# A change to a kernel

A Trainium2 kernel in raw Bass. Each change is traced through the code before it is run; then its result is given, and at the end why.

## The inputs

From the reference program:

~~~python
D_MODEL = 1024
BATCH = 1
SEQ = 512
DEPTH = 1
HEAD_DIM = 64
N_HEADS = D_MODEL // HEAD_DIM
N_HEADS_A = N_HEADS // 2
N_HEADS_B = N_HEADS - N_HEADS_A
DILATED_CONFIGS = ((128, 1), (512, 4), (2048, 16))
BLOCK = 128
KV_RANK = D_MODEL // 8
IDX_HEADS = 8
IDX_DIM = 64
IDX_SCALE = (IDX_HEADS * IDX_DIM) ** -0.5
TOPK_MAX = 256
D_FF = -(-8 * D_MODEL // (3 * 256)) * 256
EPS = 1e-6
SPLITS = (N_HEADS_A * HEAD_DIM, N_HEADS_A * HEAD_DIM, N_HEADS_A * HEAD_DIM,
          N_HEADS_B * HEAD_DIM, KV_RANK,
          IDX_HEADS * IDX_DIM, IDX_DIM, IDX_HEADS)
D_IN = sum(SPLITS)
D_MIX = 2 * D_MODEL
D_CONV = D_MIX // 2
D_LRU = D_MIX - D_CONV
CONV_GROUPS = 8
LRU_HEADS = 8
LRU_HEAD_DIM = D_LRU // LRU_HEADS
CONV_KERNEL = 31
SHORT_CONV = 4
LRU_C = 8.0
D_IN_2 = 3 * D_CONV + 2 * D_LRU
_drawn_inputs = setup_inputs
def setup_inputs(seed=0):
    out = dict(first_inputs(seed))
    for name, value in second_inputs(seed + 1).items():
        if name != "x":
            out[name + "_2"] = value
    return out
def setup_inputs(seed=0):
    import zlib
    import numpy as np
    out = dict(_drawn_inputs(seed))
    spreads = {}
    factors = {'b_ada': 3.321,
     'g_attn': 3.475,
     'kv_norm_g': 8.0,
     'g_ffn': 8.0,
     'dw_b_2': 6.475,
     'cln_g_2': 3.789,
     'cln_b_2': 8.0,
     'pw2_b_2': 7.011,
     'br_2': 46.048,
     'bi_2': 8.0}
    for name, (base, spread) in spreads.items():
        noise = np.random.default_rng([zlib.crc32(name.encode()), seed]).standard_normal(out[name].shape)
        drawn = base * np.exp(spread * noise) if base else spread * noise
        out[name] = __import__('jax').numpy.asarray(drawn.astype(out[name].dtype))
    for name, factor in factors.items():
        out[name] = (out[name] * factor).astype(out[name].dtype)
    return out
~~~

## The kernel

This version passes the check below. Parts that the changes do not touch are left out, as marked.

~~~python
from contextlib import ExitStack
import concourse.bass as bass
from concourse import mybir
F32 = mybir.dt.float32
F32R = mybir.dt.float32r
ALU = mybir.AluOpType
ACT = mybir.ActivationFunctionType
P = 128
T = 512
TT = T // P
D = 1024
KD = D // P
D_FF = 2816
# ... lines 14 to 17 left out
EPS = 1e-6
BIG = 1.0e30
NCOL = 256
CONV = 31
SHORT = 4
PADV, PADL = CONV - 1, SHORT - 1
# ... lines 24 to 26 left out
N_IN = len(W_IN_COLS)
C_OUT = N_IN
C_GU = C_OUT + 4
C_DOWN = C_GU + 2 * (D_FF // NCOL)
# ... lines 31 to 71 left out
ADA_ORD = {c: n for n, c in enumerate(list(range(ADA_FIRST, ADA_OUT)) + list(range(ADA_LOOP, ADA_DOWN)) + ADA_LATE)}
ADA_DVE = ADA_ORD[ADA_LOOP]
ADA_ACC = [o % 4 if o < ADA_ORD[ADA_ATT] else o % 2 for o in range(ADA_DVE)]
ADA_ITEMS = KD
ADA_TILE = 6
# ... lines 77 to 83 stand in the diff
TAPS_V, TAPS_LX, TAPS_BEFORE = 31, 16, 26
TAPS_A, TAPS_B = (10, 10, 10, 10), (10, 10, 10, 18)
VECS = [("b_ada", 48), ("mod_b_2", 24), ("g_attn", 8), ("g_ffn", 8), ("g_final", 8), ("norm_g_2", 8),
        ("final_g_2", 8), ("cln_g_2", 8), ("cln_b_2", 8), ("pw2_b_2", 8), ("sc_b_2", 8), ("dw_b_2", 8),
        ("br_2", 8), ("bi_2", 8), ("lam_2", 8), ("sc_w_2", 32), ("pad", 48), ("dw_w_2", 248)]
VROW = {}
_at = 0
for _name, _n in VECS:
    VROW[_name] = _at
# ... lines 93 to 95 left out
def build(nc, a, out):
    with ExitStack() as ctx:
        offset = [nc.sbuf_base + (-nc.sbuf_base) % 64]
        def fixed(name, shape, dt=F32, at=None):
            n = 4
            for s in shape[1:]:
                n *= s
            if at is None:
                at = offset[0]
                offset[0] += (n + 63) // 64 * 64
                assert offset[0] <= nc.sbuf_usable_end, (name, offset[0])
            return nc.alloc_sbuf_tensor_at(name, shape, dt, offset=at), at
        def sem(name):
            return ctx.enter_context(nc.semaphore(name))
        xT, _ = fixed("xT", [P, KD, T])
# ... lines 111 to 115 left out
        tmp = [fixed(f"tmp{b}", [P, T])[0] for b in range(4)]
        rstd, _ = fixed("rstd", [P, T])
        ident, _ = fixed("ident_sb", [P, P])
        ones, _ = fixed("ones", [P, P])
        vcol, _ = fixed("vcol", [P, 512])
        mod, _ = fixed("mod", [P, 72])
# ... lines 122 to 131 stand in the diff
        expinv, at_expinv = fixed("expinv", [P, 64])
        nothing, _ = fixed("nothing", [P, 8], at=at_expinv)
        ckv_ss, _ = fixed("ckv_ss", [P, 3, TT])
        region = offset[0]
        dist, _ = fixed("dist_sb", [P, T])
        maskA, _ = fixed("maskA_sb", [P, T])
        causal, _ = fixed("causal_sb", [P, 2, P])
# ... lines 139 to 146 left out
        x_nat, _ = fixed("x_nat", [P, TT, D], at=at_qa)
# ... lines 148 to 157 left out
        ckvT, _ = fixed("ckvT", [P, T])
        wuk, _ = fixed("wuk", [P, 4, P])
# ... lines 160 to 167 left out
        kvg, _ = fixed("kvg", [P, P])
        for b, at in enumerate((at_va, at_ka, at_qb, at_qi, at_score, at_ki, at_probsT[0], at_qa), start=2):
            ada_bufs.append(fixed(f"ada_stage{b}", [P, KD, NCOL], at=at)[0])
        ada_stage = [ada_bufs[b] for b in ADA_BUF]
        x_sq, _ = fixed("x_squared", [P, TT, D], at=at_lo)
        ada_row = [ada_acc[o % 2][:, o // 2 % 2, :] for o in range(4)]
        wiT, _ = fixed("wiT", [P, T], at=at_comb[0])
        vrow, _ = fixed("vrow", [P, 4, P], at=at_wuv)
        offset[0] = region
        ff_hi, _ = fixed("ff_hi", [P, KF, T], F32R)
        ff_lo, _ = fixed("ff_lo", [P, KF, T], F32R)
        ada2_stage, _ = fixed("ada2_stage", [P, KD, NCOL])
        ada2_acc, _ = fixed("ada2_acc", [P, NCOL])
# ... lines 181 to 185 left out
        conv, at_conv = fixed("conv", [P, KD, T])
        lgate, at_lgate = fixed("lgate", [P, KD, T])
        cgate, _ = fixed("cgate", [P, KD, T])
        wr, _ = fixed("wr_sb", [P, 8, P])
        wi, _ = fixed("wi2_sb", [P, 8, P])
        decay = [fixed(f"decay{m}", [P, T])[0] for m in range(2)]
        hidden = [fixed("hidden0", [P, T])[0], rstd]
        lru_hi, _ = fixed("lru_hi", [P, KD, T], F32R, at=at_lgate)
        lru_lo, _ = fixed("lru_lo", [P, KD, PADL + 1 + T], F32R, at=at_l)
        ln_hi, _ = fixed("ln_hi", [P, KD, T], F32R, at=at_v)
        ln_lo, _ = fixed("ln_lo", [P, KD, T], F32R, at=at_conv)
        o_nat, _ = fixed("o_nat", [P, TT, D], at=at_v)
        psum = ctx.enter_context(nc.psum_tensor("bank", [P, 8, 512], F32))
        bank = [psum[:, b, :] for b in range(8)]
        def col(name, j):
            c = VROW[name] + j
            return vcol[:, c:c + 1]
        def modc(j):
            return mod[:, j:j + 1]
        SH1, SC1, GA1, SH2, SC2, GA2, SH3, SC3, GA3 = (KD * j for j in range(9))
# ... lines 206 to 225 left out
        s_adamm = sem("ada_acc_used")
        s_mod = sem("mod_ready")
        s_set = sem("dve_set")
# ... lines 229 to 238 left out
        s_sq = sem("squares_ready")
        s_sqused = sem("squares_used")
# ... lines 241 to 251 stand in the diff
        s_u = sem("scaled_ready")
        s_ahi = sem("act_hi_ready")
# ... lines 254 to 291 left out
        s_x1 = sem("first_block_done")
# ... lines 293 to 313 left out
        s_mean = sem("mean_sum")
        s_mu = sem("mean_ready")
        s_cen = sem("centred")
# ... lines 317 to 339 left out
        def _(sp):
# ... lines 341 to 349 left out
            def ada_dma(c):
# ... lines 351 to 359 left out
                src = w.rearrange("(p t) c -> p t c", t=KD)[:, :, j * NCOL:(j + 1) * NCOL]
# ... lines 361 to 443 left out
            for s in range(2 * TT):
                half, t = divmod(s, TT)
                cols = slice(half * D // 2, (half + 1) * D // 2)
# ... lines 447 to 450 left out
        def _(pool):
# ... lines 452 to 508 left out
            for p in range(KD // 2):
# ... lines 510 to 515 left out
                for k in (2 * p, 2 * p + 1):
                    pool.wait_ge(s_lhi, k + 1)
                    nc.gpsimd.tensor_tensor(lru_lo[:, k, 0:T], hidden[k % 2][:], lru_hi[:, k, :].bitcast(F32),
                                            ALU.subtract).then_inc(s_llo, 1)
# ... lines 520 to 523 left out
        def _(pe):
# ... lines 525 to 528 left out
            def tile(dst, b, cols, n_k, rhs_hi, rhs_lo, first=True, last=True, wait=None, halfway=None):
# ... lines 530 to 539 left out
            def abreast(tiles, j, ks=range(KD)):
                for k in ks:
                    normed_parts(j, k)
                    for dst, b, cols, ready in tiles:
                        wh, wl = w_hi[b][:, k, cols], w_lo[b][:, k, cols]
                        pe.matmul(dst, wh, act_hi[:, k, :], start=(k == 0), stop=False)
                        pe.matmul(dst, wh, act_lo[:, k, :], start=False, stop=False)
                        mm = pe.matmul(dst, wl, act_hi[:, k, :], start=False, stop=(k == KD - 1))
                        if k == KD - 1:
                            mm.then_inc(ready, 1)
            def tile_tokens(dst, b, cols, t, wait=None):
                ts = slice(t * P, (t + 1) * P)
                for k in range(KD):
# ... lines 553 to 555 left out
                    pe.matmul(dst, ah, w_hi[b][:, k, cols], start=(k == 0), stop=False)
                    pe.matmul(dst, ah, w_lo[b][:, k, cols], start=False, stop=False)
# ... lines 558 to 584 stand in the diff
                for m in range(2):
                    for s in range(2):
                        mm = pe.matmul(bank[7][:, 2 * c + m:2 * c + m + 1],
                                       ada_acc[ADA_ACC[o]][:, s, m * P:(m + 1) * P], ones[:, 0:1], start=(s == 0), stop=(s == 1))
                mm.then_inc(s_adamm, 1)
            def late_products(b):
                c = ADA_LATE[b]
                pe.wait_ge(s_adaacc, ADA_ORD[c] + 1)
                for m in range(2):
                    q = 2 * (c - ADA_OUT) + m
                    for s in range(2):
                        mm = pe.matmul(bank[5][:, q:q + 1], late_acc(b)[:, s, m * P:(m + 1) * P], ones[:, 0:1],
# ... lines 597 to 620 left out
            pe.wait_ge(s_set, SETS)
# ... lines 622 to 680 left out
            for n in range(N_IN):
# ... lines 682 to 686 left out
                if n == 0:
                    chunk_ready(1)
                    dst = [acc_bank()[:] for _ in range(4)]
# ... lines 690 to 698 left out
                elif n >= 9:
                    for tp in range(2):
                        dst = acc_bank()
# ... lines 702 to 798 left out
            def first_out(k):
                if k == 0:
                    pe.wait_ge(s_qlT, NH)
                    pe.wait_ge(s_lo, C_OUT + 1)
                b, cols = C_OUT % 2, slice(0, P)
# ... lines 804 to 827 left out
            for t in range(1, KD):
                n = C_OUT + t // 2
# ... lines 830 to 832 left out
                    pe.wait_ge(s_res, t - 3)
                tile(bank[(t + 2) % 4][:], n % 2, slice((t % 2) * P, (t % 2 + 1) * P), KD, hi, lo).then_inc((s_racc, s_wused)[t % 2], 1)
# ... lines 835 to 842 stand in the diff
                for m in range(2):
                    mm = pe.matmul(bank[5][:, bass.ds(j * 2 + (2 * (ADA_LOOP - ADA_OUT) + m), 1)],
                                   ada2_acc[:, m * P:(m + 1) * P], ones[:, 0:1], start=True, stop=True)
# ... lines 846 to 863 left out
            for m2 in range(KD // 2):
                for g, (k0, kn) in enumerate(((0, 8), (8, 8), (16, 6))):
                    n = C_DOWN + 3 * m2 + g
# ... lines 867 to 876 left out
                        elif g == 2:
                            mm.then_inc(s_racc, 1)
# ... lines 879 to 886 stand in the diff
            abreast([(bank[0][:], b0, low, s_i2acc), (bank[1][:], b0, high, s_wused), (bank[2][:], b1, low, s_i2acc)], 2)
            tile(bank[3][:], b1, high, KD, hi, lo).then_inc(s_wused, 1)
# ... lines 889 to 916 left out
            def residual_tile(n0, t, rhs_hi, rhs_lo, free, ready):
# ... lines 918 to 921 left out
                tile(bank[t % 4][:], n % 2, slice((t % 2) * P, (t % 2 + 1) * P), KD, rhs_hi, rhs_lo,
                     wait=ready if t == 0 else None).then_inc((s_racc, s_wused)[t % 2], 1)
# ... lines 924 to 926 left out
            for t in range(KD):
                residual_tile(C_LRU, t, lambda k: lru_hi[:, k, :], lambda k: lru_lo[:, k, 0:T],
                              lambda t: pe.wait_ge(*((s_gate, 3 * KD - 3 + t) if t < 4 else (s_res, 2 * KD + t - 3))),
                              lru_ready)
                if t == MEAN_AFTER:
# ... lines 932 to 942 stand in the diff
                    b = (C_PW2 + q) % 2
                    pe.wait_ge(s_lo, j * 2 + (C_PW2 + q + 1))
# ... lines 945 to 949 left out
                             wait=(lambda k: pe.wait_ge(s_lnlo, k + 1)) if (q, m) == (0, 0) else None).then_inc((s_pacc, s_wused)[m], 1)
            for t in range(KD):
# ... lines 952 to 959 stand in the diff
                if t == 0:
                    pe.wait_ge(s_xf, (half + 1) * KD // 2)
                if s >= 4:
                    pe.wait_ge(s_on, s - 3)
                for q in range(4):
                    k = 4 * half + q
                    mm = pe.transpose(bank[s % 4][:, q * P:(q + 1) * P], xT[:, k, t * P:(t + 1) * P], ident[:])
                mm.then_inc(s_ot, 1)
        @block.scalar
        def _(act):
            def hi_part(n, b, half):
# ... lines 971 to 973 left out
                nc.scalar.activation(w_hi[b][:], w_stage[b][:], ACT.Copy).then_inc(s_hi, 1)
# ... lines 975 to 977 left out
            act.wait_ge(s_set, SETS)
            nc.scalar.activation(nothing[:, 4:5], eps[:, 0:1], ACT.Sqrt)
            act.wait_ge(s_vt, 1)
            nc.scalar.activation(vcol[:, 0:208], bank[6][:, 0:208], ACT.Copy).then_inc(s_vcol, 1)
            nc.scalar.activation(vcol[:, 256:504], bank[6][:, 256:504], ACT.Copy).then_inc(s_vcol, 1)
            for t in range(0, TT, 2):
                act.wait_ge(s_x[t], 16)
                nc.scalar.activation(x_sq[:, t, :], x_nat[:, t, :], ACT.Square, accum_out=cols[:, 7, t:t + 1]).then_inc(s_xsq, 1)
            act.wait_ge(s_xsq, TT // 2)
            act.wait_ge(s_xsqo, TT // 2)
            nc.scalar.activation(cols[:, 0, :], cols[:, 7, :], ACT.Sqrt, bias=eps[:, 0:1], scale=1.0 / D).then_inc(s_sd, 1)
            for k in range(0, KD, 2):
# ... lines 990 to 1015 stand in the diff
                splits[0] += 1
                for k in range(KD):
                    act.wait_ge(s_u, KD * j + k + 1)
                    nc.scalar.activation(act_hi[:, k, :], tmp[k % 2][:], ACT.Identity, bias=modc(shift + k)).then_inc(s_ahi, 1)
# ... lines 1020 to 1022 left out
            for j in range(len(ADA_PAIRS)):
                for o in (2 * j, 2 * j + 1):
# ... lines 1025 to 1027 left out
                    nc.scalar.activation(ada_row[o % 4], bank[5 + o % 2][:, 0:NCOL], ACT.Copy).then_inc(s_rowsb, 1)
                act.wait_ge(s_mod1, 2 * j + 2)
                for k in (2 * j, 2 * j + 1):
                    act.wait_ge(s_u, k + 1)
                    nc.scalar.activation(act_hi[:, k, :], tmp[k % 2][:], ACT.Identity, bias=modc(SH1 + k)).then_inc(s_ahi, 1)
# ... lines 1033 to 1110 left out
            def exponentials(s, n):
# ... lines 1112 to 1114 left out
                nc.scalar.activation(probs[s % 4][:, 0:n], tmp[s % 2][:, 0:n], ACT.Exp, bias=negmax[:, s:s + 1],
                                     scale=-1.0, accum_out=expsum[:, s:s + 1]).then_inc(s_exp, 1)
            def turned(v):
# ... lines 1118 to 1120 left out
                if kind == "A":
                    if v >= 2:
                        act.wait_ge(s_pv, through(v - 2))
                    nc.scalar.activation(pairT[v % 2][:, :, 0:i + 1, :].rearrange("p m k q -> p m (k q)"),
                                         psum[:, A_TURN[0]:A_TURN[1] + 1, 0:n], ACT.Copy).then_inc(s_pt, 2)
                else:
                    s = item(v)
                    act.wait_ge(s_pv, s - 2)
                    nc.scalar.activation(probsT[s % 3][:, 0:i + 1, :].rearrange("p k q -> p (k q)"),
                                         bank[B_TURN[s % 2]][:, 0:n], ACT.Copy).then_inc(s_pt, 1)
            qlat_copy(0)
            for tick in range(N_U + 10):
# ... lines 1133 to 1139 left out
                if 0 <= tick - 4 < N_A and UNITS[tick - 4][2] == TT - 1:
                    g = UNITS[tick - 4][1]
                    act.wait_ge(s_pv, through(tick - 4))
                    nc.scalar.activation(act_hi[:, g, :], bank[A_OUT[g % 2]][:], ACT.Copy).then_inc(s_mhi, 1)
                if N_A <= tick - 6 < N_U and UNITS[tick - 6][2] == TT - 1:
# ... lines 1145 to 1148 left out
                    nc.scalar.activation(olat[h % 2][:], bank[B_OUT[h % 2]][:], ACT.Copy).then_inc(s_oh, 1)
                if N_A <= tick - 9 < N_U and UNITS[tick - 9][2] == TT - 1:
# ... lines 1151 to 1153 left out
                    nc.scalar.activation(act_hi[half, 4 + h // 2, :], bank[3][half, :], ACT.Copy).then_inc(s_mhi, 1)
            def after(n):
# ... lines 1156 to 1165 stand in the diff
            nc.scalar.activation(nothing[:, 4:5], eps[:, 0:1], ACT.Silu).then_inc(s_silu, 2)
            with act.Fori(0, KF // 2) as j:
# ... lines 1168 to 1174 left out
            lam = vcol[:, VROW["lam_2"]:VROW["lam_2"] + KD]
            nc.scalar.activation(lam_t[:, 0, :], lam, ACT.Abs).then_inc(s_lama, 1)
            act.wait_ge(s_lama, 1)
            nc.scalar.activation(lam_t[:, 1, :], lam_t[:, 0, :], ACT.Exp, scale=-1.0).then_inc(s_lama, 1)
            act.wait_ge(s_lama, 2)
            act.wait_ge(s_lam, 2)
# ... lines 1181 to 1189 stand in the diff
            act.wait_ge(s_alo, 3 * KD)
            with act.Fori(0, KD // 2) as j:
# ... lines 1192 to 1198 left out
            def lru_gates(p):
                for k in (2 * p, 2 * p + 1):
# ... lines 1201 to 1204 left out
                    nc.scalar.activation(decay[m][:], bank[GATE_BANK[0]][:], ACT.Sigmoid, bias=col("br_2", k)).then_inc(s_r, 1)
                    act.wait_ge(s_gmm, 2 * k + 2)
                    nc.scalar.activation(tmp[2 + m][:], bank[GATE_BANK[1]][:], ACT.Sigmoid, bias=col("bi_2", k)).then_inc(s_i, 1)
                for k in (2 * p, 2 * p + 1):
                    act.wait_ge(s_r, k + 1)
                    nc.scalar.activation(l_pad[:, k, 0:T], decay[k % 2][:], ACT.Tanh, scale=lam_t[:, 5, k:k + 1]).then_inc(s_th, 1)
                for k in (2 * p, 2 * p + 1):
                    act.wait_ge(s_th, k + 1)
                    nc.scalar.activation(decay[k % 2][:], decay[k % 2][:], ACT.Exp, scale=lam_t[:, 4, k:k + 1]).then_inc(s_a, 1)
                for k in (2 * p, 2 * p + 1):
# ... lines 1215 to 1217 left out
                    nc.scalar.activation(hidden[k % 2][:], decay[k % 2][:], ACT.Square).then_inc(s_aa, 1)
            def lru_mult(p):
                for k in (2 * p, 2 * p + 1):
                    act.wait_ge(s_m, k + 1)
                    nc.scalar.activation(l_pad[:, k, 0:T], l_pad[:, k, 0:T], ACT.Sqrt).then_inc(s_mt, 1)
            def lru_high(p):
                for k in (2 * p, 2 * p + 1):
                    act.wait_ge(s_y, k + 1)
                    nc.scalar.activation(lru_hi[:, k, :], hidden[k % 2][:], ACT.Copy).then_inc(s_lhi, 1)
            act.wait_ge(s_lam, LAM_STEPS)
            for slot in range(KD, C_LRU - C_IN2):
                n = C_IN2 + slot
                dst, func, lead = ((l_pad, ACT.Copy, PADL), (lgate, ACT.Silu, 0), (cgate, ACT.Silu, 0))[(slot - KD) // 4]
# ... lines 1231 to 1243 left out
                chunk[0] += 1
                hi_part(n + 2, n % 2, (n + 2) // 2)
# ... lines 1246 to 1252 stand in the diff
                while chunk[0] < C_LRU + (VAR_AFTER + 1) // 2:
                    next_chunk()
            squares(lambda k: act.wait_ge(s_cen, k + 1), conv, between=chunks_to_var)
            for k in range(KD):
# ... lines 1257 to 1261 left out
                nc.scalar.activation(tmp[2 + k % 2][:], tmp[k % 2][:], ACT.Silu, bias=col("cln_b_2", k)).then_inc(s_lns, 1)
            while chunk[0] < C_OUT2:
                next_chunk()
            def last_tile(k):
                if k % 2:
                    after(C_OUT2 + k // 2)
                act.wait_ge(s_res, 3 * KD + k + 1)
            squares(last_tile)
            for s in range(2 * TT):
                half, t = divmod(s, TT)
                act.wait_ge(s_ot, s + 1)
                nc.scalar.activation(o_nat[:, t, half * 512:(half + 1) * 512], bank[s % 4][:], ACT.Copy).then_inc(s_on, 1)
# ... lines 1274 to 1280 stand in the diff
            for r in range(0, P, 32):
                dve.memset(fourths[r:r + 1, :], 1.0).then_inc(s_set, 1)
            dve.memset(bank[5][:, 0:NCOL], 0.0).then_inc(s_set, 1)
            assert SETS == 8
            dve.wait_ge(s_set, SETS)
            dve.wait_ge(s_vcol, 2)
            dve.memset(bank[6][:, 0:NCOL], 0.0).then_inc(s_vcol, 1)
            for t in range(1, TT, 2):
                dve.wait_ge(s_x[t], 16)
                V.tensor_tensor_reduce(x_sq[:, t, :], x_nat[:, t, :], x_nat[:, t, :], 1.0, 0.0,
                                       ALU.mult, ALU.add, cols[:, 7, t:t + 1]).then_inc(s_xsqo, 1)
            steps = [0]
            def ada_step(c, t):
# ... lines 1294 to 1302 left out
                src, w = (ada_stage[c] if late is None else late_stage[late])[:, t, :], c_act[:, 0 if c < ADA1 else 1, t:t + 1]
                part = bank[6][:, (t % 2) * NCOL:(t % 2 + 1) * NCOL]
                if t == KD - 2 and late is None:
# ... lines 1306 to 1308 left out
                if t < 2:
                    i = V.tensor_scalar(part, src, w, None, ALU.mult)
                else:
                    dve.wait_ge(s_adastep, steps[0] - 1)
                    i = V.scalar_tensor_tensor(part if t < KD - 2 else acc[:, t % 2, :], src, w, part, ALU.mult, ALU.add)
                i.then_inc(s_adaacc if t == KD - 1 else s_adastep, 1)
                steps[0] += t < KD - 1
            dve.wait_ge(s_cact, 1)
# ... lines 1317 to 1333 stand in the diff
                i.then_inc(s_colstep, 1)
                dve.wait_ge(s_colstep, links[0])
# ... lines 1336 to 1359 stand in the diff
                splits[0] += 1
                for k in range(KD + 1):
                    if k < KD:
                        if k >= 2:
                            dve.wait_ge(s_alo, KD * j + k - 1)
                        V.scalar_tensor_tensor(tmp[k % 2][:], xT[:, k, :], scale1[:, slot, k:k + 1], rstd[:],
                                               ALU.mult, ALU.mult).then_inc(s_u, 1)
                    if k >= 1:
                        dve.wait_ge(s_ahi, KD * j + k)
                        V.scalar_tensor_tensor(act_lo[:, k - 1, :], tmp[(k - 1) % 2][:], modc(shift + k - 1),
                                               act_hi[:, k - 1, :].bitcast(F32), ALU.add, ALU.subtract).then_inc(s_alo, 1)
            sds[0] += 1
            dve.wait_ge(s_sd, sds[0])
# ... lines 1373 to 1375 left out
            for k in range(1, KD, 2):
                dve.wait_ge(s_xt, k + 1)
                V.tensor_copy(xT[:, k, :], bank[X_BANK[k]][:]).then_inc(s_xTo, 1)
            dve.wait_ge(s_hi, 2)
            dve.wait_ge(s_lo, 1)
            V.tensor_tensor(w_lo[1][:], w_stage[1][:], w_hi[1][:].bitcast(F32), ALU.subtract).then_inc(s_lo, 1)
            nm = [0]
            def fold(gain, sc, slot):
                nm[0] += 1
                V.scalar_tensor_tensor(scale1[:, slot, :], mod[:, sc:sc + KD], 1.0,
                                       vcol[:, VROW[gain]:VROW[gain] + KD], ALU.add, ALU.mult).then_inc(s_mod, 1)
            halves = lambda t, j: t[:, 0:2 * KD].rearrange("p (s k) -> p s k", s=2)[:, :, 2 * j:2 * j + 2]
            dve.wait_ge(s_spread, 1)
# ... lines 1389 to 1391 left out
            for j in range(len(ADA_PAIRS)):
                ks = slice(2 * j, 2 * j + 2)
                dve.wait_ge(s_rowmm, 2 * j + 2)
                V.tensor_tensor(halves(mod, j), halves(bank[7], j), halves(vcol, j), ALU.add).then_inc(s_mod1, 1)
                dve.wait_ge(s_mod1, 2 * j + 1)
                V.scalar_tensor_tensor(scale1[:, 0, ks], mod[:, SC1 + 2 * j:SC1 + 2 * j + 2], 1.0,
                                       vcol[:, VROW["g_attn"] + 2 * j:VROW["g_attn"] + 2 * j + 2], ALU.add, ALU.mult).then_inc(s_mod1, 1)
# ... lines 1399 to 1422 left out
            def score_sum(p, m):
                i, g = PAIRS[p]
                h, n, s = 2 * g + m, P * (i + 1), 2 * p + m
                src, w = bank[logit_banks(p)[m]][:, 0:n], wi_sb[:, i, h:h + 1]
# ... lines 1427 to 1508 left out
            def low_pair(g):
                dve.wait_ge(s_mhi, g + 1)
                V.tensor_tensor(act_lo[:, g, :], bank[A_OUT[g % 2]][:], act_hi[:, g, :].bitcast(F32), ALU.subtract).then_inc(s_mlo, 1)
            def low(h):
                half, k = slice(HD * (h % 2), HD * (h % 2) + HD), 4 + h // 2
                dve.wait_ge(s_mhi, NH // 2 + h + 1)
                V.tensor_tensor(act_lo[half, k, :], bank[3][half, :], act_hi[half, k, :].bitcast(F32), ALU.subtract).then_inc(s_mlo, 1)
# ... lines 1516 to 1526 left out
            def residual(n0, gain, groups=1, gained=False, turn=0, between=0, chunks=()):
                r0 = added[0]
                added[0] += KD
                for k in range(KD + 1):
                    ada_more(between, chunks)
                    if k < KD:
                        dve.wait_ge(*((s_wused, n0 + groups * (k // 2 + 1)) if k % 2 else (s_racc, (r0 + k) // 2 + 1)))
                        V.scalar_tensor_tensor(xT[:, k, :], bank[(k + turn) % 4][:], gain(k), xT[:, k, :], ALU.mult, ALU.add).then_inc(s_res, 1)
                    if k >= 1:
                        add_squares(k - 1, gained)
            def residual_2(n0, r0, t):
                dve.wait_ge(*((s_wused, n0 + t // 2 + 1) if t % 2 else (s_racc, (r0 + t) // 2 + 1)))
                V.scalar_tensor_tensor(xT[:, t, :], bank[t % 4][:], scale1[:, 3, t:t + 1], xT[:, t, :],
                                       ALU.mult, ALU.add).then_inc(s_res, 1)
            ada_done[0] = 0
            residual(C_OUT, lambda k: modc(GA1 + k), turn=2, between=ADA_TILE, chunks=list(range(ADA_ATT, ADA_OUT)))
            dve.wait_ge(s_adamm, ADA_DVE)
            ms = slice(2 * ADA_ATT, 2 * ADA_OUT)
# ... lines 1545 to 1553 stand in the diff
            dve.memset(nothing[:, 1:2], 0.0).then_inc(s_up, 2)
            dve.memset(nothing[:, 3:4], 0.0).then_inc(s_fflo, 2)
            with dve.Fori(0, KF // 2) as j:
                dve.wait_ge(s_adaloop, j * 16 + 16)
                dve.wait_ge(s_adamm, j + ADA_DVE)
                for t in range(KD):
                    src, w = ada2_stage[:, t, :], c_act[:, 1, t:t + 1]
                    if t == 0:
                        V.tensor_scalar(bank[4][:, 0:NCOL], src, w, None, ALU.mult).then_inc(s_adastep, 1)
                    else:
                        dve.wait_ge(s_adastep, j * (KD - 1) + (ada_steps + t))
                        V.scalar_tensor_tensor(ada2_acc[:] if t == KD - 1 else bank[4][:, 0:NCOL], src, w, bank[4][:, 0:NCOL],
                                               ALU.mult, ALU.add).then_inc(s_adaacc if t == KD - 1 else s_adastep, 1)
# ... lines 1567 to 1574 left out
                for m in range(2):
                    dve.wait_ge(s_ffhi, j * 2 + (1 + m))
                    V.tensor_tensor(ff_lo[:, bass.ds(j * 2 + m, 1), :], tmp[2 + m][:].rearrange("p (o t) -> p o t", o=1),
                                    ff_hi[:, bass.ds(j * 2 + m, 1), :].bitcast(F32), ALU.subtract).then_inc(s_fflo, 1)
            dve.wait_ge(s_adamm, ADA_DVE + KF // 2)
            ms = slice(2 * ADA_LOOP, 2 * ADA_DOWN)
            V.tensor_tensor(mod[:, ms], bank[5][:, 2 * (ADA_LOOP - ADA_OUT):2 * (ADA_DOWN - ADA_OUT)], vcol[:, ms], ALU.add).then_inc(s_mod, 1)
            dve.wait_ge(s_mod, 6)
            fold("norm_g_2", SC3, 2)
            steps[0] += KF // 2 * (KD - 1)
# ... lines 1585 to 1590 stand in the diff
            def lam_link(i):
                ls[0] += 1
                i.then_inc(s_lam, 1)
                dve.wait_ge(s_lam, ls[0])
            dve.wait_ge(s_lama, 2)
            lam_link(V.tensor_scalar(L(2), L(1), 1.0, None, ALU.add))
            lam_link(V.tensor_scalar(L(0), L(2), -1.0, 1e-37, ALU.add, ALU.max))
            dve.wait_ge(s_lama, 3)
            lam_link(V.reciprocal(L(6), L(0)))
# ... lines 1600 to 1603 left out
            lam_link(V.tensor_tensor(L(6), L(6), L(5), ALU.add))
            lam_link(V.tensor_scalar(L(7), lam, -1.0, 0.0, ALU.mult, ALU.max))
            lam_link(V.tensor_tensor(L(6), L(6), L(7), ALU.add))
# ... lines 1607 to 1610 left out
            V.tensor_tensor(scale1[:, 0, :], scale1[:, 2, :], vcol[:, VROW["g_final"]:VROW["g_final"] + KD], ALU.mult).then_inc(s_mod, 1)
            dve.wait_ge(s_adamm, len(ADA_ORD))
            for m0, m1 in ((2 * ADA_OUT, 2 * ADA_LOOP), (2 * ADA_DOWN, 72)):
                V.tensor_tensor(mod[:, m0:m1], bank[5][:, m0 - 2 * ADA_OUT:m1 - 2 * ADA_OUT], vcol[:, m0:m1], ALU.add).then_inc(s_mod, 1)
# ... lines 1615 to 1629 stand in the diff
            taps_done = [0]
            def convolve(count):
                for _ in range(min(count, len(taps) - taps_done[0])):
                    k, tap = taps[taps_done[0]]
                    src, w = v_pad[:, k, tap:tap + T], col("dw_w_2", 8 * tap + k)
# ... lines 1635 to 1637 left out
                    if tap == 0:
                        dve.wait_ge(s_v, 2 + k + 1)
                        V.tensor_scalar(acc, src, w, col("dw_b_2", k), ALU.mult, ALU.add).then_inc(s_conv, 1)
                    else:
                        V.scalar_tensor_tensor(conv[:, k, :] if tap == CONV - 1 else acc, src, w, acc,
                                               ALU.mult, ALU.add).then_inc(s_conv, 1)
# ... lines 1644 to 1651 left out
            def short_conv(p):
                for tap in range(SHORT):
                    for k in (2 * p, 2 * p + 1):
                        src = l_pad[:, k, tap:tap + T]
# ... lines 1656 to 1669 left out
            for p in range(KD // 2):
# ... lines 1671 to 1678 left out
                for k in ks:
                    dve.wait_ge(s_aa, k + 1)
                    V.scalar_tensor_tensor(l_pad[:, k, 0:T], hidden[k % 2][:], 1.0, l_pad[:, k, 0:T], ALU.add, ALU.mult).then_inc(s_m, 1)
# ... lines 1682 to 1686 left out
                for k in ks:
                    dve.wait_ge(s_bx, k + 1)
                    V.tensor_tensor_scan(hidden[k % 2][:], decay[k % 2][:], tmp[2 + k % 2][:], 0.0, ALU.mult, ALU.add).then_inc(s_scan, 1)
# ... lines 1690 to 1692 left out
            for k in range(1, KD):
                if k >= 2:
                    dve.wait_ge(s_csum, k - 1)
                V.tensor_tensor(tmp[3][:], (conv[:, 0, :] if k == 1 else tmp[3][:]), conv[:, k, :], ALU.add).then_inc(s_csum, 1)
            dve.wait_ge(s_x1, KD)
            for t in range(MEAN_AFTER + 1):
# ... lines 1699 to 1713 stand in the diff
                    if k >= 2:
                        dve.wait_ge(s_lns, k - 1)
                    V.scalar_tensor_tensor(tmp[k % 2][:], conv[:, k, :], col("cln_g_2", k), bank[4][:], ALU.mult, ALU.mult).then_inc(s_lnu, 1)
                if k >= 1:
# ... lines 1718 to 1720 left out
                    V.tensor_tensor(ln_lo[:, k - 1, :], tmp[2 + (k - 1) % 2][:], ln_hi[:, k - 1, :].bitcast(F32), ALU.subtract).then_inc(s_lnlo, 1)
# ... lines 1722 to 1727 left out
            for k in range(KD):
# ... lines 1729 to 1731 left out
                V.scalar_tensor_tensor(tmp[k % 2][:], bank[k % 4][:], col("pw2_b_2", k), cgate[:, k, :], ALU.add, ALU.mult).then_inc(s_yc, 1)
# ... lines 1733 to 1735 left out
                V.tensor_tensor(act_lo[:, k, :], tmp[k % 2][:], act_hi[:, k, :].bitcast(F32), ALU.subtract).then_inc(s_yclo, 1)
            for t in range(KD + 1):
                if t < KD:
# ... lines 1739 to 1747 stand in the diff
NCONST = 4
CKV_STEPS = 2 * TT + 1
# ... lines 1750 to 1752 left out
_INS = ["x", "c", "w_ada", "b_ada", "g_attn", "w_in", "kv_norm_g", "w_uk", "w_uv", "w_out", "g_ffn", "w_gu",
        "w_down", "g_final", "c_2", "norm_g_2", "mod_w_2", "mod_b_2", "w_in_2", "dw_w_2", "dw_b_2", "cln_g_2",
        "cln_b_2", "pw2_w_2", "pw2_b_2", "sc_w_2", "sc_b_2", "wr_2", "br_2", "wi_2", "bi_2", "lam_2", "w_out_2",
        "final_g_2"]
_OUT = (1, T, D)
# ... lines 1758 to 1794 left out
~~~

## The check

Each version is built for the chip and then run in the instruction-level simulator with its race detector on. The run must end, and the outputs must be finite and agree with the reference within bounds. A version can fail by a data race, a semaphore race, a deadlock, NaN or inf, wrong values, a read of memory that it has not written, or a refusal by the build. The simulator fills memory that was never written with NaN and refuses most reads of bytes that still belong to an earlier tile. The race detector takes semaphore waits and drains, with what follows from them, as order. Queue order serves between TensorE's matmuls and transposes, except in the row-tile case below; on another engine it does not order a compute instruction's write after an earlier compute instruction's read, whatever the distance. It also counts as data races, when nothing orders them, two engines on one PSUM bank and 32-partition quadrant, reads included; two matmuls from different row tiles of one tiling mode into one bank and quadrant; and two Pool instructions in which different Q7 cores both read or both write the same 16 partitions, the cores being counted from each operand's start partition. A wait on an engine's compute instruction covers its earlier compute instructions. Most reads of SBUF or PSUM bytes last written under another tensor's name are refused, padding included.

## Change 1, to the kernel above

~~~diff
--- before.py
+++ after.py
@@ -77,7 +77,10 @@
 LRU_SLOT = 10
 CONV_BANK = (6, 7)
 GATE_BANK = (4, 5)
-MEAN_AFTER, VAR_AFTER, SPREAD_AFTER = 1, 3, 4
+MEAN_AFTER, VAR_AFTER = 1, 3
+MEAN_BANK = 6
+def square_bank(k):
+    return 4 + k % 2
 LN_CHUNKS = (3,)
 RES_AT = (3, 5, 7)
 WARM = 4
@@ -122,10 +125,11 @@
         scale1, _ = fixed("scale1", [P, 4, KD])
         c_sb, _ = fixed("c_sb", [P, 2, KD])
         c_act, _ = fixed("c_act", [P, 2, KD])
-        eps, _ = fixed("eps", [P, 1])
+        eps, _ = fixed("eps", [P, 2])
         lam_t, _ = fixed("lam_t", [P, 8, KD])
         wi_sb, _ = fixed("wi_sb", [P, TT, 8])
         negmax, at_negmax = fixed("negmax", [P, 64])
+        gains2, _ = fixed("shifted_gains", [P, 2, KD], at=at_negmax)
         cols, _ = fixed("norm_columns", [P, 8, TT], at=at_negmax)
         fourths, _ = fixed("fourths", [P, 1], at=at_negmax + 192)
         expsum, _ = fixed("expsum", [P, 64])
@@ -241,11 +245,12 @@
         s_gsq = sem("gained_squares_ready")
         s_gsqused = sem("gained_squares_added")
         s_col = sem("column_sums_ready")
-        s_mq = sem("second_mean_square_ready")
         s_diag = sem("diagonal_ready")
-        s_diag1 = sem("second_diagonal_ready")
         s_spread = sem("rstd_spread")
-        s_spread1 = sem("second_rstd_spread")
+        s_gcol = sem("gained_sums_ready")
+        s_sdg = sem("gained_deviation_ready")
+        s_g2 = sem("gains_squared")
+        s_gains = sem("shifted_gains_ready")
         s_colstep = sem("column_step")
         s_csum = sem("conv_added_up")
         s_sd = sem("deviation_ready")
@@ -558,27 +563,23 @@
                     mm = pe.matmul(dst, al, w_hi[b][:, k, cols], start=False, stop=(k == KD - 1))
                 return mm
             norms = [0]
-            def column_sums(more=None):
+            def keep_warm(count, b):
+                for _ in range(count):
+                    pe.matmul(bank[b][:, 0:P], ones[:], ones[:], start=True, stop=True)
+            def square_sums(gained=False, idle=3):
                 norms[0] += 1
-                pe.wait_ge(s_sqused, (KD - 1) * norms[0])
-                if more is not None:
-                    pe.wait_ge(s_gsqused, KD - 1)
-                for g, src in enumerate((rstd, more) if more is not None else (rstd,)):
-                    for t in range(TT):
-                        mm = pe.matmul(bank[4][:, g * TT + t:g * TT + t + 1], src[:, t * P:(t + 1) * P], ones[:, 0:1],
-                                       start=True, stop=True)
-                mm.then_inc(s_col, 1)
-                keep_warm(WARM // 2)
-            def keep_warm(count):
-                for _ in range(count):
-                    pe.matmul(bank[6][:, 0:P], ones[:], ones[:], start=True, stop=True)
-            def spread(more=None):
-                pe.wait_ge(s_diag, TT * (norms[0] + 1))
-                mm = pe.matmul(bank[4][:], ones[:], rstd[:], start=True, stop=True).then_inc(s_spread, 1)
-                if more is not None:
-                    pe.wait_ge(s_diag1, TT)
-                    pe.matmul(bank[5][:], ones[:], more[:], start=True, stop=True).then_inc(s_spread1, 1)
-                keep_warm(WARM)
+                j = norms[0]
+                if gained:
+                    pe.wait_ge(s_gsqused, KD - 2)
+                    pe.matmul(bank[5][:], ones[:], tmp[2][:], start=True, stop=False)
+                pe.wait_ge(s_sqused, (KD - 2) * j)
+                pe.matmul(bank[4][:], ones[:], rstd[:], start=True, stop=False)
+                if gained:
+                    pe.wait_ge(s_gsq, KD)
+                    pe.matmul(bank[5][:], ones[:], tmp[3][:], start=False, stop=True).then_inc(s_gcol, 1)
+                pe.wait_ge(s_sq, KD * j)
+                pe.matmul(bank[4][:], ones[:], tmp[1][:], start=False, stop=True).then_inc(s_col, 1)
+                keep_warm(WARM, idle)
             def ada_products(c):
                 o = ADA_ORD[c]
                 pe.wait_ge(s_adaacc, o + 1)
@@ -835,8 +836,7 @@
                 while ada_at[0] < ADA_OUT and ADA_ITEMS * (ada_at[0] - ADA_ATT + 1) <= ADA_TILE * t:
                     ada_products(ada_at[0])
                     ada_at[0] += 1
-            column_sums()
-            spread()
+            square_sums()
             pe.wait_ge(s_res, KD)
             def gu_modulations(j):
                 pe.wait_ge(s_adaacc, j + (ADA_DVE + 1))
@@ -879,8 +879,7 @@
                 if m2 == 0:
                     for b in range(len(ADA_LATE)):
                         late_products(b)
-            column_sums(tmp[2])
-            spread(tmp[2])
+            square_sums(gained=True)
             pe.wait_ge(s_res, 2 * KD)
             b0, b1 = C_IN2 % 2, (C_IN2 + 1) % 2
             pe.wait_ge(s_lo, C_IN2 + 2)
@@ -932,11 +931,9 @@
                     pe.wait_ge(s_csum, KD - 1)
                     pe.wait_ge(s_r, KD)
                     pe.wait_ge(s_i, KD)
-                    pe.matmul(bank[5][:], ones[:], tmp[3][:], start=True, stop=True).then_inc(s_mean, 1)
+                    pe.matmul(bank[MEAN_BANK][:], ones[:], tmp[3][:], start=True, stop=True).then_inc(s_mean, 1)
                 if t == VAR_AFTER:
-                    column_sums()
-                if t == SPREAD_AFTER:
-                    spread()
+                    square_sums(idle=7)
             pe.wait_ge(s_res, 3 * KD - 4)
             with pe.Fori(0, 2) as j:
                 for q in range(2):
@@ -952,8 +949,7 @@
                 residual_tile(C_OUT2, t, hi, lo,
                               lambda t: pe.wait_ge(*((s_yc, 4 + 4 + t + 1) if t < 4 else (s_res, 3 * KD + t - 3))),
                               lambda k: pe.wait_ge(s_yclo, k + 1))
-            column_sums()
-            spread()
+            square_sums()
             pe.wait_ge(s_res, 4 * KD)
             for s in range(2 * TT):
                 half, t = divmod(s, TT)
@@ -990,26 +986,31 @@
                 act.wait_ge(s_xt, k + 1)
                 nc.scalar.activation(xT[:, k, :], bank[X_BANK[k]][:], ACT.Copy).then_inc(s_xTr, 1)
             norms = [0]
-            def squares(ready, src=None, gains=None, between=None):
+            def squares(ready, src=None, gains=False, between=None, behind=None):
                 norms[0] += 1
                 j = norms[0]
                 nc.scalar.activation(nothing[:, 4:5], eps[:, 0:1], ACT.Sqrt)
                 for k in range(KD):
                     ready(k)
-                    if k >= 3:
-                        act.wait_ge(s_sqused, (KD - 1) * (j - 1) + k - 2)
-                    nc.scalar.activation((tmp[k % 2] if k else rstd)[:], (src or xT)[:, k, :], ACT.Square).then_inc(s_sq, 1)
                     if gains:
-                        if k >= 2:
+                        if 2 <= k < KD - 1:
                             act.wait_ge(s_gsqused, k - 1)
-                        nc.scalar.activation(tmp[3 if k else 2][:], xT[:, k, :], ACT.Square, scale=col(gains, k)).then_inc(s_gsq, 1)
+                        dst = tmp[2] if k == 0 else tmp[3] if k == KD - 1 else bank[6]
+                        nc.scalar.activation(dst[:], xT[:, k, :], ACT.Square, scale=gains2[:, 1, k:k + 1]).then_inc(s_gsq, 1)
+                    if 3 <= k < KD - 1:
+                        act.wait_ge(s_sqused, (KD - 2) * (j - 1) + k - 2)
+                    dst = rstd if k == 0 else tmp[1] if k == KD - 1 else bank[square_bank(k)]
+                    nc.scalar.activation(dst[:], (src or xT)[:, k, :], ACT.Square).then_inc(s_sq, 1)
+                if gains:
+                    act.wait_ge(s_gcol, 1)
+                    nc.scalar.activation(bank[6][:], bank[5][:], ACT.Sqrt, bias=eps[:, 1:2], scale=1.0 / D).then_inc(s_sdg, 1)
+                if behind:
+                    behind()
                 if between:
                     between()
                 act.wait_ge(s_col, j)
-                nc.scalar.activation(cols[:, 0, :], bank[4][:, 0:TT], ACT.Sqrt, bias=eps[:, 0:1], scale=1.0 / D).then_inc(s_sd, 1)
-                if gains:
-                    act.wait_ge(s_mq, 1)
-                    nc.scalar.activation(cols[:, 4, :], cols[:, 3, :], ACT.Sqrt, bias=eps[:, 0:1], scale=1.0 / D).then_inc(s_sd, 1)
+                d = bank[7 if gains else 5]
+                nc.scalar.activation(d[:], bank[4][:], ACT.Sqrt, bias=eps[:, 0:1], scale=1.0 / D).then_inc(s_sd, 1)
             splits = [0]
             def act_hi_parts(shift):
                 j = splits[0]
@@ -1156,10 +1157,11 @@
                 if n + 2 < C_END:
                     hi_part(n + 2, n % 2, (n + 2) // 2)
             def out_tile(k):
-                if k % 2:
+                if k % 2 and k < KD - 1:
                     after(C_OUT + k // 2)
                 act.wait_ge(s_res, k + 1)
             squares(out_tile)
+            after(C_OUT + 3)
             act.wait_ge(s_mod, 3)
             act_hi_parts(SH2)
             act.wait_ge(s_alo, 2 * KD)
@@ -1181,9 +1183,13 @@
             nc.scalar.activation(lam_t[:, 3, :], lam_t[:, 2, :], ACT.Ln).then_inc(s_lama, 1)
             def down_tile(k):
                 for g in ((2,) if k % 2 else (0, 1)):
-                    after(C_DOWN + 3 * (k // 2) + g)
+                    if k < KD - 1:
+                        after(C_DOWN + 3 * (k // 2) + g)
                 act.wait_ge(s_res, KD + k + 1)
-            squares(down_tile, gains="g_final")
+            act.wait_ge(s_g2, 1)
+            nc.scalar.activation(gains2[:, 1, :], gains2[:, 0, :], ACT.Sqrt, bias=eps[:, 0:1]).then_inc(s_gains, 1)
+            act.wait_ge(s_gains, 1)
+            squares(down_tile, gains=True, behind=lambda: after(C_DOWN + 11))
             act.wait_ge(s_mod, 6)
             act_hi_parts(SH3)
             nc.scalar.activation(nothing[:, 4:5], eps[:, 0:1], ACT.Sigmoid).then_inc(s_sig, 2)
@@ -1246,7 +1252,7 @@
             for _ in range((MEAN_AFTER + 1) // 2):
                 next_chunk()
             act.wait_ge(s_mean, 1)
-            nc.scalar.activation(tmp[2][:], bank[5][:], ACT.Copy, scale=1.0 / D).then_inc(s_mu, 1)
+            nc.scalar.activation(bank[MEAN_BANK][:], bank[MEAN_BANK][:], ACT.Copy, scale=1.0 / D).then_inc(s_mu, 1)
             act.wait_ge(s_gx, KD)
             act.wait_ge(s_llo, KD)
             def chunks_to_var():
@@ -1274,7 +1280,8 @@
         @block.vector
         def _(dve):
             V = nc.vector
-            dve.memset(eps[:], EPS).then_inc(s_set, 1)
+            dve.memset(eps[:, 1:2], EPS * EPS)
+            dve.memset(eps[:, 0:1], EPS).then_inc(s_set, 1)
             dve.memset(ones[:], 1.0).then_inc(s_set, 1)
             dve.memset(fourths[:], 0.0).then_inc(s_set, 1)
             dve.wait_ge(s_set, 3)
@@ -1317,17 +1324,17 @@
             norms = [0]
             def add_squares(k, gained=False):
                 j = norms[0] + 1
-                if k == 0:
+                if k in (0, KD - 1):
                     return
-                dve.wait_ge(s_sq, KD * (j - 1) + k + 1)
-                if k >= 2:
-                    dve.wait_ge(s_sqused, (KD - 1) * (j - 1) + k - 1)
-                V.tensor_tensor(rstd[:], rstd[:], tmp[k % 2][:], ALU.add).then_inc(s_sqused, 1)
                 if gained:
                     dve.wait_ge(s_gsq, k + 1)
                     if k >= 2:
                         dve.wait_ge(s_gsqused, k - 1)
-                    V.tensor_tensor(tmp[2][:], tmp[2][:], tmp[3][:], ALU.add).then_inc(s_gsqused, 1)
+                    V.tensor_tensor(tmp[2][:], bank[6][:], tmp[2][:], ALU.add).then_inc(s_gsqused, 1)
+                dve.wait_ge(s_sq, KD * (j - 1) + k + 1)
+                if k >= 2:
+                    dve.wait_ge(s_sqused, (KD - 2) * (j - 1) + k - 1)
+                V.tensor_tensor(rstd[:], bank[square_bank(k)][:], rstd[:], ALU.add).then_inc(s_sqused, 1)
             sds, links = [0], [0]
             def link(i):
                 links[0] += 1
@@ -1336,24 +1343,11 @@
             def diagonal(dst, c, ready):
                 for t in range(TT):
                     V.tensor_scalar(dst[:, t * P:(t + 1) * P], ident[:], cols[:, c, t:t + 1], None, ALU.mult).then_inc(ready, 1)
-            def rstd_columns():
+            def inverse(dst, src):
                 norms[0] += 1
                 sds[0] += 1
                 dve.wait_ge(s_sd, sds[0])
-                link(V.reciprocal(cols[:, 1, :], cols[:, 0, :]))
-                diagonal(rstd, 1, s_diag)
-            def rstd_columns_2():
-                norms[0] += 1
-                dve.wait_ge(s_sd, sds[0] + 1)
-                link(V.reciprocal(cols[:, 1, :], cols[:, 0, :]))
-                link(V.tensor_tensor(cols[:, 2, :], cols[:, 1, :], cols[:, 1, :], ALU.mult))
-                V.tensor_tensor(cols[:, 3, :], cols[:, 2, :], bank[4][:, TT:2 * TT], ALU.mult).then_inc(s_mq, 1)
-                diagonal(tmp[2], 1, s_diag1)
-                sds[0] += 2
-                dve.wait_ge(s_sd, sds[0])
-                link(V.reciprocal(cols[:, 5, :], cols[:, 4, :]))
-                link(V.tensor_tensor(cols[:, 6, :], cols[:, 5, :], cols[:, 1, :], ALU.mult))
-                diagonal(rstd, 6, s_diag)
+                link(V.reciprocal(dst[:], src[:]))
             splits = [0]
             def normed(slot, shift, rstd):
                 j = splits[0]
@@ -1545,9 +1539,8 @@
             V.tensor_tensor(mod[:, ms], bank[7][:, ms], vcol[:, ms], ALU.add).then_inc(s_mod, 1)
             dve.wait_ge(s_mod, 4)
             fold("g_ffn", SC2, 1)
-            rstd_columns()
+            inverse(bank[4], bank[5])
             dve.wait_ge(s_res, KD)
-            dve.wait_ge(s_spread, 2)
             dve.wait_ge(s_mod, 5)
             normed(1, SH2, bank[4])
             ada_steps = steps[0]
@@ -1585,6 +1578,8 @@
             dve.wait_ge(s_fflo, 2 + KF)
             ada_done[0] = 0
             ada_more(ADA_ITEMS * len(ADA_LATE), ADA_LATE)
+            g = vcol[:, VROW["g_final"]:VROW["g_final"] + KD]
+            V.tensor_tensor(gains2[:, 0, :], g, g, ALU.mult).then_inc(s_g2, 1)
             lam = vcol[:, VROW["lam_2"]:VROW["lam_2"] + KD]
             L = lambda r: lam_t[:, r, :]
             ls = [0]
@@ -1615,15 +1610,16 @@
             dve.wait_ge(s_mod, 10)
             V.tensor_scalar(scale1[:, 3, :], mod[:, GA3:GA3 + KD], 1.0, None, ALU.add).then_inc(s_mod, 1)
             residual(C_DOWN, lambda k: modc(GA2 + k), 3, gained=True)
-            rstd_columns_2()
+            dve.wait_ge(s_sdg, 1)
+            link(V.reciprocal(bank[5][:], bank[6][:]))
             dve.wait_ge(s_res, 2 * KD)
             dve.wait_ge(s_mod, 11)
-            dve.wait_ge(s_spread, 3)
-            normed(0, SH3, bank[4])
-            dve.wait_ge(s_spread1, 1)
+            dve.wait_ge(s_col, 2)
+            normed(0, SH3, bank[5])
+            inverse(bank[4], bank[7])
             dve.wait_ge(s_u, 3 * KD)
             for k in range(KD):
-                V.scalar_tensor_tensor(xT[:, k, :], xT[:, k, :], col("g_final", k), bank[5][:], ALU.mult, ALU.mult).then_inc(s_x1, 1)
+                V.scalar_tensor_tensor(xT[:, k, :], xT[:, k, :], col("g_final", k), bank[4][:], ALU.mult, ALU.mult).then_inc(s_x1, 1)
             V.memset(v_pad[:, :, 0:PADV], 0.0).then_inc(s_v, 1)
             V.memset(l_pad[:, :, 0:PADL], 0.0).then_inc(s_v, 1)
             taps = [(k, tap) for p in range(KD // 2) for tap in range(CONV) for k in (2 * p, 2 * p + 1)]
@@ -1699,15 +1695,14 @@
                 residual_2(C_LRU, 2 * KD, t)
             dve.wait_ge(s_mu, 1)
             for k in range(KD):
-                V.tensor_tensor(conv[:, k, :], conv[:, k, :], tmp[2][:], ALU.subtract).then_inc(s_cen, 1)
+                V.tensor_tensor(conv[:, k, :], conv[:, k, :], bank[MEAN_BANK][:], ALU.subtract).then_inc(s_cen, 1)
                 if k >= 1:
                     add_squares(k - 1)
             add_squares(KD - 1)
             for t in range(MEAN_AFTER + 1, VAR_AFTER + 1):
                 residual_2(C_LRU, 2 * KD, t)
             dve.wait_ge(s_cen, KD)
-            rstd_columns()
-            dve.wait_ge(s_spread, 4)
+            inverse(bank[4], bank[5])
             t = VAR_AFTER + 1
             for k in range(KD + 1):
                 if k < KD:
@@ -1739,9 +1734,8 @@
                     residual_2(C_OUT2, 3 * KD, t)
                 if t >= 1:
                     add_squares(t - 1)
-            rstd_columns()
+            inverse(bank[4], bank[5])
             dve.wait_ge(s_res, 4 * KD)
-            dve.wait_ge(s_spread, 5)
             for k in range(KD):
                 V.scalar_tensor_tensor(xT[:, k, :], xT[:, k, :], col("final_g_2", k), bank[4][:], ALU.mult, ALU.mult).then_inc(s_xf, 1)
 VROWS = (128, 80, 128, 120)
~~~

### Trace

1. The hunks, in order.
 - Constants: `SPREAD_AFTER` goes; `MEAN_BANK = 6` and `square_bank(k) = 4 + k % 2` arrive.
 - Allocation: `eps` becomes [P,2]; `gains2` [P,2,8] is laid at `at_negmax`.
 - Semaphores: `s_mq`, `s_diag1`, `s_spread1` go; `s_gcol`, `s_sdg`, `s_g2`, `s_gains` come.
 - PE helpers: `column_sums`/`spread` become `square_sums`, an all-ones fp32 matmul into bank 4 (and bank 5 if gained), then `keep_warm` into bank 3 or 7.
 - PE call sites: four norms; the mean goes to bank 6.
 - ACT `squares`: destinations rstd, banks 4/5, tmp[1]; gained ones tmp[2], bank 6, tmp[3]; Sqrt goes to bank 5, or 7 when gained.
 - ACT: the last `after` of two norms moves later; `gains2[:, 1]` is made; the mean copy is in place in bank 6.
 - DVE: the eps memsets, `add_squares`, `inverse`, the gains product, the x1 scaling from bank 4, centring from bank 6.

2. Space and set-up. `eps` at 4 or 8 bytes pads to 64 either way. `gains2` takes bytes 0–63 of negmax's 256; `fourths` at 192 is untouched. The memset of `eps[:, 1:2]` has no increment, but the next memset on DVE increments `s_set`, and a wait on an engine's compute instruction covers its earlier compute instructions. The increment count stays 8. One semaphore is added net.

3. Is `gains2` read under the right name? It overlays `negmax` and `cols`. DVE writes `gains2[:, 0, :]` after the feed-forward loop, then ACT waits `s_g2` 1, writes row 1, waits `s_gains` 1, and reads `gains2[:, 1, k:k+1]`. In the printed lines `negmax` is used in attention and `cols` in the first norm, both earlier; the later `cols` users are deleted. Both rows are last written as `gains2`.

4. Is the new algebra right? Formerly the product was r1·r2, with r1² = 1/(mean x² + e) and r2² = 1/(r1²·mean(g²x²) + e). So (r1·r2)² = 1/(mean(g²x²) + e·mean x² + e²) = 1/(mean((g²+e)x²) + e²). The code has scale sqrt(g²+EPS) squared, and bias `eps[:, 1:2]` = EPS². It matches, and e² = 1e-12 is an ordinary fp32 value.

5. Plain squares, norm 1 (j=1). k=0 goes to rstd, k=1 to bank 5, k=2 to bank 4. k=3 to bank 5 waits `s_sqused` ≥ 1, the DVE add of k=1. k=6 to bank 4 waits ≥ 4, the add of k=4. k=7 goes to tmp[1]. DVE adds k=1..6, hence 6 increments per norm, matching `(KD - 2) * j`. While ACT writes one bank DVE reads the other. The add for k=2 waits `s_sqused` 1, so rstd's read-after-write is ordered. Each add has one PSUM input, as the Trainium skill's PSUM page requires.

6. PE side. Bank 4 is written after `s_sqused` 6j, so DVE's read of k=6 there is over. `start=True` on rstd clears bank 4, and tmp[1] accumulates with `start=False` after `s_sq` 8j. Seven squares in rstd plus one in tmp[1] are all eight. The ones matrix puts the sum on all 128 partitions, so no diagonal is needed. ACT waits `s_col` j, reads bank 4, writes bank 5; DVE's k=5 read of bank 5 precedes through `s_sqused`. `inverse(bank[4], bank[5])` waits `s_sd`, which ends ACT's read of bank 4, and `link` waits before use.

7. Does `keep_warm` collide? Norm 1: bank 3 holds t=1 and t=5; PE has passed `s_sq` 8, whose ACT instruction followed `s_res` 8. Norm 2: bank 3 holds k=0 and 4, covered likewise. Norm 4: bank 3 holds t=7, the very last tile; `last_tile` waits `s_res` 32 before the square that gives `s_sq` 32, so DVE's read is finished. Norm 3 uses bank 7; `CONV_BANK` work precedes the `s_csum` that PE waited for, as far as printed lines show.

8. Gained norm. ACT writes tmp[2], then bank 6 for k=1..6, waiting `s_gsqused` k-1 from k=2; DVE reads bank 6 and adds into tmp[2], six increments. k=7 goes to tmp[3]. Earlier bank 6 use by `ada_step` precedes `s_res`. Can PE's first matmul into bank 5 meet DVE's plain read of bank 5 at k=5? PE waits only `s_gsqused` 6 there. In `add_squares(6)` the gained add is issued after the whole of `add_squares(5)`, and the wait covers that earlier read. ACT's last write to bank 5 was k=5, before it. Closed.

9. Order of the two groups: bank 5 start, bank 4 start, bank 5 stop, bank 4 stop. By the Trainium skill's PSUM page `first_mm` clears its own bank only, so the interleave keeps both sums. `s_gcol` lets ACT read bank 5 and write bank 6 (DVE's last bank 6 read is behind `s_gsqused` 6). DVE waits `s_sdg` before overwriting bank 5.

10. Does `normed(0, SH3, bank[5])` overwrite tmp[1] under PE? `dve.wait_ge(s_col, 2)` stands before it and `s_col` 2 is on the tmp[1] matmul. Then `inverse(bank[4], bank[7])` waits `s_sd` 3: one increment from the first norm, one from norm 1, one here. x1 waits `s_u` 24 before rewriting xT. PE's abreast tiles use banks 0–3. The middle of the second projection's PE loop is left out, so its banks cannot be read; the printed destinations there are 0–3, and gate matmuls into 4/5 use values that DVE's short convolution makes after x1.

11. Bank 5 in norms 1 and 2 against modulation columns. Loop columns are written after `s_adaacc` increments that DVE issues after `inverse` and `normed`, and are read before the down residual. Late columns are read after `s_adamm`, also before it. The squares of norm 2 need `s_res`. No live column is overwritten.

12. Deadlock through the moved `after`? For norm 2, `after(C_DOWN + 10)` stays at k=6 and prepares C_IN2; `after(C_DOWN + 11)` now follows `s_sdg`. PE asks for C_IN2 + 2 chunks only past `square_sums`, which needs squares and adds alone. ACT's `s_gcol` wait therefore ends. In norm 1, `after(C_OUT + 3)` follows `squares` in the same way. The body of `hi_part`, which `after` calls, is left out in part.

13. Norm 3. PE writes bank 6 after `s_csum` 7, `s_r` 8 and `s_i` 8; the latter two end ACT's reads of gate banks 4/5 before ACT, past `s_mean`, writes squares there. rstd is `hidden[1]`; `s_gx` and `s_llo` are still awaited. ACT rewrites bank 6 in place, DVE reads it after `s_mu`. PE at t=3 waits `s_sq` 24 and `s_sqused` 18, needing only `s_cen`, which DVE makes after tiles 0 and 1. Without the t=4 spread nothing waits on `s_spread` above 1.

14. The riskiest new access is PE's start into bank 5 behind `s_gsqused` 6 alone; the gained add standing ahead of the plain one in `add_squares`, after all of k=5, closes it. No fault was found in what is printed; the residue is the unseen PE loop and the left-out lines of `hi_part`. The forecast is a pass.

Verdict before the run: it passes the check (chance of passing: 86 in 100).

### Result

The version passed the check.

## Why change 1 passed

A near version failed with a data race:

~~~text
PsumBankConflict: PSUM bank conflict (core 0): PE WRITE(bank) and the earlier DVE READ(bank) both use PSUM bank 7, partitions 0-31, and nothing orders them: the earlier instruction is DVE instruction #557 and engine PE is only synchronized with DVE instructions through #556.
Prior Instruction I-7147 : DVE TensorTensor wait:S[ada_acc_used]>=12 out=[dt.float32@mod_66_set+32:[[72, 128], [1, 8]]] in=[dt.float32@bank_set+3616:[[4096, 128], [1, 8]], dt.float32@vcol_65_set+32:[[512, 128], [1, 8]]] op=AluOpType.add  update:S[mod_ready]++1
[cut]
~~~

From that version to this one:

~~~diff
--- before.py
+++ after.py
@@ -564,8 +564,8 @@
                 return mm
             norms = [0]
-            def keep_warm(count):
+            def keep_warm(count, b):
                 for _ in range(count):
-                    pe.matmul(bank[7][:, P:2 * P], ones[:], ones[:], start=True, stop=True)
-            def square_sums(gained=False):
+                    pe.matmul(bank[b][:, 0:P], ones[:], ones[:], start=True, stop=True)
+            def square_sums(gained=False, idle=3):
                 norms[0] += 1
                 j = norms[0]
@@ -580,5 +580,5 @@
                 pe.wait_ge(s_sq, KD * j)
                 pe.matmul(bank[4][:], ones[:], tmp[1][:], start=False, stop=True).then_inc(s_col, 1)
-                keep_warm(WARM)
+                keep_warm(WARM, idle)
             def ada_products(c):
                 o = ADA_ORD[c]
@@ -934,5 +934,5 @@
                     pe.matmul(bank[MEAN_BANK][:], ones[:], tmp[3][:], start=True, stop=True).then_inc(s_mean, 1)
                 if t == VAR_AFTER:
-                    square_sums()
+                    square_sums(idle=7)
             pe.wait_ge(s_res, 3 * KD - 4)
             with pe.Fori(0, 2) as j:
@@ -1615,4 +1615,5 @@
             dve.wait_ge(s_res, 2 * KD)
             dve.wait_ge(s_mod, 11)
+            dve.wait_ge(s_col, 2)
             normed(0, SH3, bank[5])
             inverse(bank[4], bank[7])
~~~

The dummy matmuls of `keep_warm` were the easiest thing to break: their values are never used, but each writes a whole-quadrant PSUM output that must not meet a DVE read. In the near version they always wrote `bank[7][:, P:2 * P]`. The message names a DVE TensorTensor reading offset 3616 = 7·512 + 32 and writing `mod` at 32. That is `V.tensor_tensor(mod[:, ms], bank[7][:, ms], vcol[:, ms], ALU.add)`, issued after the first residual.

The PE instruction is cut, but of the lines that differ only the bank of `keep_warm` can remove this conflict, and the place fits the call in the first `square_sums()`. The other difference, `dve.wait_ge(s_col, 2)`, comes later on DVE than #557; it keeps the write of tmp[1] in `normed` behind PE's read of it, which this message does not report. Its waits cover DVE only through #556, likely the last `s_sqused` add, and the read is #557. Disjoint columns do not help: the check counts bank and quadrant, and the Trainium skill's PSUM page says the same of the chip.

Here `idle=3` sends that norm to bank 3, whose last tile (t=5) was read before `s_res` 8, behind `s_sq` 8. The third norm needs a bank other than 3, here `square_sums(idle=7)`, since bank 3 then holds tile t=3, which DVE adds only after its squares (bank 3 there: not run); by then the `mod` read is long past.

The trace in hindsight. The forecast was right. Step 7 decided it: it took the idle bank norm by norm and found each earlier DVE read behind a wait. It missed that the `mod` read of bank 7 rules out bank 7 in norm 1, and that t=3 rules out bank 3 in norm 3. Step 14 named bank 5 as riskiest; the near run failed on bank 7.

Step 7 is false in "Norm 2: bank 3 holds k=0 and 4": `residual(C_DOWN, ...)` leaves `turn` at 0, so `bank[(k + turn) % 4]` puts k=3 and k=7 in bank 3. The conclusion stands, because the square that gives `s_sq` 16 waits for `s_res` 16.

Step 13 is false in "needing only `s_cen`": before those squares ACT also waits `s_gx` 8 and `s_llo` 8, and `s_sqused` 18 needs DVE's adds. The conclusion stands.

Steps 10 and 12 rested partly on the left-out PE loop and the left-out lines of `hi_part`; the pass settles both for the simulator.

To carry over. When dummy matmuls are placed in a PSUM bank, check for each call which engine last reads that bank and whether the waits already passed cover that very read; other columns of the bank do not separate them.
